# A change to a kernel

A Trainium2 kernel in Tile. Each change is traced through the code before it is run; then its result is given, and at the end why.

## The inputs

From the reference program:

~~~python
D_MODEL = 2048
BATCH = 1
SEQ = 256
DEPTH = 2
GRID_W = 64
CTX_LEN = 256
EPS = 1e-6
NA_HEADS = 16
NA_HEAD_DIM = 128
NA_WIDTH = NA_HEADS * NA_HEAD_DIM
NA_KH = 8
NA_KW = 16
SSD_HEAD_DIM = 64
SSD_WIDTH = D_MODEL
SSD_HEADS = SSD_WIDTH // SSD_HEAD_DIM
SSD_GROUPS = 8
SSD_HPG = SSD_HEADS // SSD_GROUPS
SSD_STATE = 128
SSD_CONV = 5
SSD_CHUNK = 128
SSD_XBC = SSD_WIDTH + 2 * SSD_GROUPS * SSD_STATE
SC_WIDTH = D_MODEL
SC_CONV = 3
MIX_WIDTH = NA_WIDTH + SSD_WIDTH
COL_Q = 0
COL_GATE_A = COL_Q + NA_WIDTH
COL_Z = COL_GATE_A + NA_WIDTH
COL_K = COL_Z + SSD_WIDTH
COL_V = COL_K + NA_WIDTH
COL_XBC = COL_V + NA_WIDTH
COL_DT = COL_XBC + SSD_XBC
EVEN_IN = COL_DT + 2 * SSD_HEADS
ODD_IN = 4 * SC_WIDTH
N_EVEN = (DEPTH + 1) // 2
N_ODD = DEPTH // 2
kernel_name = 'hybrid_natten_ssd_shortconv_dit'
_drawn_inputs = setup_inputs
def setup_inputs(seed: int = 0) -> dict:
    key = jax.random.key(seed)
    ks = jax.random.split(key, 21)
    nrm = jax.random.normal
    dt0 = jnp.exp(jax.random.uniform(ks[11], (N_EVEN, 2, SSD_HEADS), minval=float(np.log(1e-3)), maxval=float(np.log(1e-1))))
    return {
        'x': nrm(ks[0], (BATCH, SEQ, D_MODEL), jnp.float32),
        'c': nrm(ks[1], (BATCH, D_MODEL), jnp.float32),
        'ctx': nrm(ks[2], (BATCH, CTX_LEN, D_MODEL), jnp.float32),
        'c_ctx': nrm(ks[3], (D_MODEL,), jnp.float32),
        'ada_w': nrm(ks[4], (DEPTH, D_MODEL, 3 * D_MODEL), jnp.float32) * (0.5 * D_MODEL ** -0.5),
        'ada_b': nrm(ks[5], (DEPTH, 3 * D_MODEL), jnp.float32) * 0.02,
        'norm_g': 1.0 + 0.05 * nrm(ks[6], (DEPTH, D_MODEL), jnp.float32),
        'na_ssd_w_in': nrm(ks[7], (N_EVEN, D_MODEL, EVEN_IN), jnp.float32) * D_MODEL ** -0.5,
        'ssd_conv_w': nrm(ks[8], (N_EVEN, SSD_CONV, SSD_XBC), jnp.float32) * SSD_CONV ** -0.5,
        'ssd_conv_b': nrm(ks[9], (N_EVEN, SSD_XBC), jnp.float32) * 0.02,
        'ssd_a_log': jnp.log(jax.random.uniform(ks[10], (N_EVEN, 2, SSD_HEADS), minval=1.0, maxval=16.0)),
        'ssd_dt_bias': dt0 + jnp.log(-jnp.expm1(-dt0)),
        'ssd_d': 1.0 + 0.1 * nrm(ks[12], (N_EVEN, SSD_HEADS), jnp.float32),
        'ssd_norm_g': 1.0 + 0.05 * nrm(ks[13], (N_EVEN, SSD_WIDTH), jnp.float32),
        'q_norm_g': 1.0 + 0.05 * nrm(ks[14], (N_EVEN, NA_HEAD_DIM), jnp.float32),
        'k_norm_g': 1.0 + 0.05 * nrm(ks[15], (N_EVEN, NA_HEAD_DIM), jnp.float32),
        'na_rpb': nrm(ks[16], (N_EVEN, NA_HEADS, 2 * NA_KH - 1, 2 * NA_KW - 1), jnp.float32) * 0.1,
        'na_ssd_w_out': nrm(ks[17], (N_EVEN, MIX_WIDTH, D_MODEL), jnp.float32) * MIX_WIDTH ** -0.5,
        'sc_w_in': nrm(ks[18], (N_ODD, D_MODEL, ODD_IN), jnp.float32) * D_MODEL ** -0.5,
        'sc_conv_w': nrm(ks[19], (N_ODD, SC_CONV, SC_WIDTH), jnp.float32) * SC_CONV ** -0.5,
        'sc_w_out': nrm(ks[20], (N_ODD, SC_WIDTH, D_MODEL), jnp.float32) * SC_WIDTH ** -0.5,
    }
def setup_inputs(seed=0):
    import zlib
    import numpy as np
    out = dict(_drawn_inputs(seed))
    spreads = {}
    factors = {'ctx': 3.036,
     'ssd_conv_b': 8.0,
     'ssd_d': 7.602,
     'ssd_norm_g': 4.706,
     'q_norm_g': 8.0,
     'k_norm_g': 8.0,
     'na_rpb': 64.0}
    for name, (base, spread) in spreads.items():
        noise = np.random.default_rng([zlib.crc32(name.encode()), seed]).standard_normal(out[name].shape)
        drawn = base * np.exp(spread * noise) if base else spread * noise
        out[name] = jnp.asarray(drawn.astype(out[name].dtype))
    for name, factor in factors.items():
        out[name] = (out[name] * factor).astype(out[name].dtype)
    return out
~~~

## The kernel

This version passes the check below. Parts that the changes do not touch are left out, as marked.

~~~python
from collections import defaultdict, deque
from contextlib import ExitStack
import concourse.bass as bass
import concourse.tile as tile
from concourse import mybir
from concourse._compat import with_exitstack
F32 = mybir.dt.float32
F32R = mybir.dt.float32r
AF = mybir.ActivationFunctionType
ALU = mybir.AluOpType
AX = mybir.AxisListType
D = 2048
KB = 16
EPS = 1e-6
COL_Q, COL_G, COL_Z, COL_K, COL_V, COL_X = 0, 2048, 4096, 6144, 8192, 10240
COL_B, COL_C, COL_DT = 12288, 13312, 14336
_off = {}
_n = 0
for _name, _w in (("c", 16), ("cc", 16), ("g0", 16), ("ab0", 48), ("g1", 16), ("ab1", 48), ("cw", 160), ("cb", 32),
                  ("sg", 16), ("qg", 1), ("kg", 1), ("scw", 48), ("dtb", 1), ("alog", 1), ("dcol", 16)):
    _off[_name] = (_n, _n + _w)
    _n += _w
NSMALL, NFIRST = _n, 96
_coff = {}
_n = 0
for _name, _w in (("ident", 128), ("sel", 2), ("mhalf", 32), ("strip", 640), ("mask", 64)):
    _coff[_name] = (_n, _n + _w)
    _n += _w
NCONST, CFIRST = _n, 162
class Plan:
    NAMES = {"PE": "PE", "DVE": "DVE", "Activation": "ACT", "Pool": "POOL", "SP": "SP"}
    RATE = 270.0
    def __init__(self):
        self.t = dict.fromkeys(("PE", "DVE", "ACT", "POOL", "SP"), 0.0)
        self.w, self.r, self.last = defaultdict(float), defaultdict(float), defaultdict(float)
        self.dma = 0.0
        self.pool = (0.0, 0.0)
    def keys(self, ap):
        a, n = ap.ap, ap.tensor.name
        if type(ap.tensor).__name__ == "Tile" and not n.startswith("dram"):
            lo = ap.offset % a[0][0] if a[0][0] else ap.offset
            hi = lo + sum(abs(s) * (c - 1) for s, c in a[1:])
            return [(n, u) for u in range(lo // 128, hi // 128 + 1)]
        if n.startswith("in_") or n.startswith("out_"):
            return []
        hi = ap.offset + sum(abs(s) * (c - 1) for s, c in a)
        return [(n, u) for u in range(ap.offset // 256, hi // 256 + 1)]
    def ready(self, aps):
        return max((self.w[k] for a in aps for k in self.keys(a)), default=0.0)
    @staticmethod
    def size(a):
        n = 1
        for _, c in a.ap[1:]:
            n *= c
        return n
# ... lines 56 to 78 left out
    def psum(aps):
        return any(a.tensor.name.startswith("bank") for a in aps)
    def add(self, b):
        i = b.ins
        e, op = self.NAMES[str(i.engine).split(".")[-1]], i.opcode
        ins = [x.bass_ap for x in i.ins if hasattr(x, "bass_ap")]
        outs = [x.bass_ap for x in i.outs if hasattr(x, "bass_ap")]
        ki, ko = [k for a in ins for k in self.keys(a)], [k for a in outs for k in self.keys(a)]
        s = self.t[e]
        for k in ki:
            s = max(s, self.w[k] + 60)
        for k in ko:
            s = max(s, 0.0 if e == "PE" else self.w[k] + 60, self.r[k] + 60)
        if op == "DMACopy":
            n = 4
            for _, c in outs[0].ap:
                n *= c
            self.t[e] = s + 450
            if e == "SP":
                self.dma = max(self.dma, s + 1000) + n / self.RATE
                done = free = self.dma + 1000
            else:
                done = free = max(self.dma, s + 1000) + n / self.RATE + 2500
        else:
            d, lat = self.cost(e, op, i, ins, outs)
            if e == "DVE" and not self.psum(ins + outs) and self.pool[0] <= s < self.pool[1]:
                s = self.pool[1]
            if e == "POOL":
                self.pool = (s, s + d)
            self.t[e] = s + d
            free, done = s + d, s + d + lat
        for k in ki:
            self.r[k] = max(self.r[k], free)
            self.last[k[0]] = max(self.last[k[0]], free)
        for k in ko:
            self.w[k] = done
            self.last[k[0]] = max(self.last[k[0]], done)
        return b
class Task:
    def __init__(self, gen, tmps=0, halves=0):
        self.gen, self.tmps, self.halves, self.cond, self.on = gen, tmps, halves, None, False
@with_exitstack
def kernel_body(ctx: ExitStack, tc, x, cx, ada_w, ada_b, w_in, w_out, sc_in, sc_out, rpb, small, const,
                       strict, rows, out):
    nc = tc.nc
    PS = bass.MemoryType.PSUM
    sb = ctx.enter_context(tc.tile_pool(name="sb", bufs=1))
    pj = ctx.enter_context(tc.tile_pool(name="pj", bufs=1, space=PS))
    dr = ctx.enter_context(tc.tile_pool(name="dr", bufs=1, space=bass.MemoryType.DRAM))
    ctx.enter_context(tc.manual_schedule())
    V, S, G, T, DMA = nc.vector, nc.scalar, nc.gpsimd, nc.tensor, nc.sync
    DMA2 = nc.scalar
    plan = Plan()
    E = plan.add
    def st(shape, tag, dt=F32, name=None):
        return sb.tile(list(shape), dt, tag=tag, name=name or tag, bufs=1)
    def drt(shape, name):
        return dr.tile(list(shape), F32, name="dram_" + name)
    NTMP, NHALF, NRAW, NW = 10, 9, 5, 3
    free_t = [st([128, 512], f"tmp{k}") for k in range(NTMP)]
    free_h = [st([128, 256], f"half{k}") for k in range(NHALF)]
    free_b = [pj.tile([128, 512], F32, tag=f"bank{k}", name=f"bank{k}", bufs=1) for k in range(8)]
    free_r = [st([128, 1024], f"raw{k}") for k in range(NRAW)]
    WH = [st([128, 1024], f"wH{k}", F32R) for k in range(NW)]
    WL = [st([128, 1024], f"wL{k}", F32R) for k in range(NW)]
    KT, QT, Vt, gt = st([128, 4, 512], "KT", F32R), st([128, 4, 256], "QT", F32R), st([128, 4, 512], "Vt"), st([128, 4, 256], "gt")
    KL, QL = st([128, 4, 512], "KL", F32R), st([128, 4, 256], "QL", F32R)
    sz, xtm, yi = st([128, 4, 256], "sz"), st([128, 2, 512], "xtm"), st([128, 4, 256], "yi")
    PT = [st([128, 4, 256], f"PT{k}") for k in range(2)]
    spare = [t.rearrange("p a b -> p (a b)") for t in (PT[0], PT[1], xtm, yi)]
    free_r += spare
    spare_names = {t.tensor.name for t in spare}
    def take(pool):
        b = min(pool, key=lambda a: plan.last[a.tensor.name])
        pool[:] = [a for a in pool if a is not b]
        return b
    tmp, half, raw_ = (lambda: take(free_t)), (lambda: take(free_h)), (lambda: take(free_r))
    two = lambda ap: ap.rearrange("p (a b) -> p a b", a=2)
    four = lambda ap: ap.rearrange("p (a b) -> p a b", a=4)
    def mm(o, l, r, start, stop):
        E(T.matmul(o, l, r, start=start, stop=stop, skip_group_check=True))
    def turn(o, i):
        k = i.shape[0]
        E(T.transpose(o, i, ident if k == 128 else ident[:k, :k]))
    urgent, side, back = [], [], []
    got = set()
    HOR = ((urgent, 4500.0), (side, 2500.0), (back, 1500.0))
    budget = [NTMP, NHALF]
    reserve = [0]
    def spawn(q, gen, tmps=0, halves=0):
        q.append(Task(gen, tmps, halves))
    def cap(task, tmps, halves):
        budget[0] += task.tmps - tmps
        budget[1] += task.halves - halves
        task.tmps, task.halves = tmps, halves
    def begin(task):
        if task.on:
            return True
        if task.tmps > budget[0] or task.halves > budget[1]:
            return False
        budget[0] -= task.tmps
        budget[1] -= task.halves
        task.on = True
        run(None, task)
        return True
    def run(q, task):
        while True:
            try:
                task.cond = next(task.gen)
            except StopIteration:
                cap(task, 0, 0)
                task.cond = "end"
                return
            if task.cond[0] != "cap":
                return
            cap(task, *task.cond[1:])
    def grow(task):
        _, t, h = task.cond
        if t - task.tmps > budget[0] or h - task.halves > budget[1]:
            return False
        cap(task, t, h)
        return True
    def may(task, hor, isurg):
        eng, aps, nb = task.cond
# ... lines 203 to 225 left out
    def sweep(q):
        q[:] = [t for t in q if t.cond != "end"]
    hold = [False]
    halfsplit = []
    def pump():
        splits_try()
        again = True
        while again:
            again = False
            for q, hor in HOR[:2] if hold[0] else HOR:
# ... lines 236 to 247 left out
                if again:
                    break
    def force(ok, qs=(urgent, side)):
        pump()
        while not ok():
            best = None
            for q in qs:
                for task in list(q):
# ... lines 256 to 260 left out
                    eng, f, nb = task.cond
                    if eng in ("if", "grow"):
                        if not (f() if eng == "if" else f - task.tmps <= budget[0] and nb - task.halves <= budget[1]):
                            continue
                        when_ = 0.0
                    else:
                        if len(free_b) < nb:
                            continue
                        when_ = max(plan.t["ACT" if eng == "AQ" else eng], plan.ready(f))
                    if best is None or when_ < best[0]:
                        best = (when_, q, task)
            if best is None:
                raise RuntimeError("nothing to emit: " + str([(k, t.on, t.cond if t.cond is None else t.cond[0],
                                   t.gen.__name__) for k, q in enumerate((urgent, side, back)) for t in q]) + str(budget)
                                   + str(len(free_b)))
            if best[2].cond[0] == "grow":
                grow(best[2])
            run(best[1], best[2])
            sweep(best[1])
            pump()
    def banks(n):
        force(lambda: len(free_b) >= n)
        return [take(free_b) for _ in range(n)]
    def bank():
        return take(free_b)
    def give(pool, *bs):
        pool.extend(bs)
    W_ = lambda eng, *aps, nb=0: (eng, aps, nb)
    when = lambda f: ("if", f, 0)
    sm = st([128, NSMALL], "small")
    E(DMA.dma_start(sm[:, :NFIRST], small[:, :NFIRST]))
    cs_ = st([128, NCONST], "const")
    E(DMA.dma_start(cs_[:, :CFIRST], const[:, :CFIRST]))
    P_ = lambda n: sm[:, _off[n][0]:_off[n][1]]
    C_ = lambda n: cs_[:, _coff[n][0]:_coff[n][1]]
    ident, strip, mask, mhalf = C_("ident"), C_("strip"), C_("mask"), C_("mhalf")
    U, ONES, L = strip[:, 128:256], strip[:, 256:384], strip[:, 384:512]
    loads, wq = deque(), deque()
    pos = dict(load=0, split=0, use=0)
    RAW, HL = {}, {}
    onload = {}
    later = deque()
    started = [False]
    ngem = [0]
    def issue():
        while (loads or later) and (free_r or (loads and callable(loads[0]))):
            if loads and callable(loads[0]):
                loads.popleft()()
                continue
            if later and (not loads or (ngem[0] < loads[0][7] and len(RAW) - ngem[0] >= 5 - loads[0][7])):
                kind, key, w, r0, nb, c0, n = later.popleft()
                ngem[0] += 1
# ... lines 313 to 322 left out
    def weight(w, r0, nb, c0, n):
        loads.append(("w", nw[0], w, r0, nb, c0, n, room[0]))
        nw[0] += 1
    lows = deque()
    def split():
        k = pos["split"]
        raw, v = RAW.pop(k)
        nb, n = v.shape[1], v.shape[2]
        if n == 64:
            while lows:
                low_part()
            W = WH[k % NW].rearrange("p (b c) -> p b c", b=nb)
# ... lines 335 to 341 left out
        H = WH[k % NW][:, :nb * n].rearrange("p (b c) -> p b c", b=nb)
# ... lines 343 to 346 left out
    def low_part():
        k, H, Lo, v, raw = lows.popleft()
        E(V.tensor_tensor(out=Lo, in0=v, in1=H.bitcast(F32), op=ALU.subtract))
        HL[k] = (H, Lo)
        give_raw(raw)
        issue()
    def lows_try():
        while lows and not hold[0] and plan.ready([lows[0][1]]) <= max(plan.t["PE"], plan.t["DVE"]) + 200:
            low_part()
# ... lines 356 to 359 left out
        def rest():
            E(V.tensor_tensor(out=Lo[:, b], in0=v[:, b], in1=H[:, b].bitcast(F32), op=ALU.subtract))
            if b:
                RAW.pop(0)
                HL[0] = (H, Lo)
                pos["split"] += 1
                give_raw(raw)
                issue()
        halfsplit.append(rest)
    def splits_try():
        if hold[0]:
            return
        lows_try()
        while pos["split"] < pos["use"] + NW and pos["split"] in RAW:
            if plan.ready([RAW[pos["split"]][1]]) > max(plan.t["PE"], plan.t["ACT"]) + 300:
                return
            split()
            lows_try()
    def use(ahead=0):
        k = pos["use"] + ahead
        while pos["split"] <= k:
            while pos["split"] not in RAW:
                issue()
                if pos["split"] not in RAW:
                    force(lambda: pos["split"] in RAW, (urgent, side, back))
            split()
        while k not in HL:
            low_part()
        splits_try()
        return HL.pop(k)
    def used():
        pos["use"] += 1
        splits_try()
    def q_ada(j, *parts):
        for part, base in ((0, 2048), (1, 0)):
            if parts and part not in parts:
                continue
            for q in range(4):
                loads.append(("a", ("ada", j, part, q), ada_w[0], q * 512, 4, base + j * 256, 256, 2))
    def q_proj(w, c0, nc_, rows=D):
        room[0] = 2 if w is w_in and c0 >= COL_K else 1
        nb = 1024 // nc_
        for r0 in range(0, rows, nb * 128):
            weight(w, r0, nb, c0, nc_)
    def give_raw(raw):
        if not (spare_names and started[0] and raw.tensor.name in spare_names):
            free_r.append(raw)
    def later_loads():
        started[0] = True
        free_r[:] = [a for a in free_r if a.tensor.name not in spare_names]
        for n in range(16):
            lay = 0 if n < 4 else 1
            c0 = 4096 + n * 512 if n < 4 else (n - 4) * 512
            for k in range(8):
                later.append(("g", ("gem", n, k), ada_w[lay], k * 256, 2, c0, 512))
    CK, CV, CQ, CG = (lambda a: COL_K + a * 512), (lambda a: COL_V + a * 512), (lambda a: a * 512), (lambda a: COL_G + a * 512)
# ... lines 416 to 419 left out
    E(V.scalar_tensor_tensor(out=cth, in0=cth, scalar=1.0, in1=sm[:, 0:32], op0=ALU.add, op1=ALU.mult))
    csil = st([128, 32], "csil")
    E(V.tensor_scalar(out=csil, in0=cth, scalar1=0.5, scalar2=None, op0=ALU.mult))
    E(V.tensor_copy(cpad[:, :, 0], csil[:, 0:16]))
    E(V.tensor_copy(cpad[:, :, 1], csil[:, 16:32]))
    def w_seg(j, *cs):
        for c in cs:
            weight(w_in, j * 256, 2, c(0), 512)
# ... lines 428 to 456 left out
        for ip in order:
# ... lines 458 to 465 left out
    def rstd(o, s, n, eps, w):
        E(V.tensor_scalar(out=o, in0=s, scalar1=1.0 / n, scalar2=eps, op0=ALU.mult, op1=ALU.add))
        E(G.tensor_tensor(out=o, in0=o, in1=mhalf[:, :w], op=ALU.pow))
    XS = {}
    ssq = st([128, 16], "ssq")
    def x_load(t):
        src = x if t < 2 else cx
        r0 = (t % 2) * 128
        for q in range(4):
            xt = st([128, 512], f"hH{4 * t + q}", name=f"xs{4 * t + q}")
            E(DMA.dma_start(xt, src[r0:r0 + 128, q * 512:(q + 1) * 512]))
            XS[4 * t + q] = xt
# ... lines 478 to 481 left out
    E(V.tensor_scalar(out=bs1, in0=P_("ab0")[:, 16:32], scalar1=1.0, scalar2=None, op0=ALU.add))
# ... lines 483 to 497 left out
        E(V.tensor_reduce(out=rx[:, t:t + 1], in_=ssq[:, 4 * t:4 * t + 4], axis=AX.X, op=ALU.add))
# ... lines 499 to 520 left out
    def x_gen(c):
        ts = (2 * c, 2 * c + 1)
        for t in ts:
            yield from x_norm(t)
            if c:
                yield from x_pair(0, (t,))
        for k2 in range(c, KB // 2):
            yield from x_pair(k2, ts)
    hH, hL = [None] * KB, [None] * KB
    def mm_act(ps, actH, actL, H, Lo, first, last):
        for t in range(len(ps)):
            tt = slice(t * 128, (t + 1) * 128)
            o = ps[t][:, :H.shape[-1]]
            mm(o, actH[:, tt], H, first, False)
            mm(o, actH[:, tt], Lo, False, False)
            mm(o, actL[:, tt], H, False, last)
            pump()
    def mm_ws(ps, actH, actL, H, Lo, n, first, last):
        for b in range(H.shape[-1] // 128):
            bb = slice(b * 128, (b + 1) * 128)
            if n == 512:
                o, f = ps[b], first
            else:
                o, f = ps[b // 2][:, (b % 2) * 256:(b % 2) * 256 + 256], first and b % 2 == 0
            mm(o, H[:, bb], actH[:, :n], f, False)
            mm(o, H[:, bb], actL[:, :n], False, False)
            mm(o, Lo[:, bb], actH[:, :n], False, last)
            if n == 512 or b % 2:
                pump()
    def mm_both(ps, act, H, Lo, first, last):
        for b, o in enumerate(ps):
            bb = slice(b * 128, (b + 1) * 128)
            mm(o, H[:, bb], act, first, False)
            mm(o[:, :256], Lo[:, bb], act[:, :256], False, last)
            if b % 2:
                pump()
    def chunk(kb0, kind, ps, first, last, lhs=None):
        H, Lo = use()
        nb = H.shape[1]
# ... lines 560 to 570 left out
    free_rows = [0]
    def proj(nc_, kind, ps, nxt, leave=False):
        nb = 1024 // nc_
        for kb in range(0, KB, nb):
            if kb + 2 * nb >= KB:
                reserve[0] = nxt
            chunk(kb, kind, ps, kb == 0, kb + nb >= KB)
            if leave:
                free_rows[0] = kb + nb
        reserve[0] = 0
# ... lines 581 to 649 left out
    bias = [st([128, 3, 256], f"bias{k}") for k in range(2)]
# ... lines 651 to 654 left out
    def part_gen(j, key, t, o, p):
        yield when(lambda: j == 0 or ("part", j - 1, key, t) in got)
        yield W_("ACT" if j == 0 else "DVE", p)
        if j == 0:
            E(S.copy(o, p))
        else:
            E(V.tensor_tensor(out=o, in0=o, in1=p, op=ALU.add))
        give(free_b, p)
        got.add(("part", j, key, t))
# ... lines 664 to 718 left out
    def rows_(j, key, t, ps, HLo, first, last):
        for k in range(2):
            kb = 2 * j + k
            tt = slice(t * 128, (t + 1) * 128)
            mm(ps, hH[kb][:, tt], HLo[0][:, k], first and k == 0, False)
            mm(ps, hL[kb][:, tt], HLo[0][:, k], False, False)
            mm(ps, hH[kb][:, tt], HLo[1][:, k], False, last and k == 1)
            pump()
    pars = {"K": parK, "V": parV}
    def kv(j, key, t, HLo):
        ps, = banks(1)
        rows_(j, key, t, ps, HLo, True, True)
        spawn(urgent, part_gen(j, key, t, pars[key][t], ps))
    def b_part(j):
        H, Lo = use()
        for k in range(2):
            mm_ws(psB0, hH[2 * j + k], hL[2 * j + k], H[:, k], Lo[:, k], 512, j == 0 and k == 0, j == 7 and k == 1)
        used()
    for j in range(8):
# ... lines 738 to 761 left out
        else:
# ... lines 763 to 770 left out
            b_part(j)
    force(lambda: all(("part", 7, key, t) in got for key in "KV" for t in range(4)), (urgent,))
    got.add(("V", 0))
    cwh = st([128, 160], "cwh")
    E(V.tensor_scalar(out=cwh, in0=P_("cw"), scalar1=0.5, scalar2=None, op0=ALU.mult))
    cbh = st([128, 32], "cbh")
    E(V.tensor_scalar(out=cbh, in0=P_("cb"), scalar1=0.5, scalar2=None, op0=ALU.mult))
    scwh = st([128, 48], "scwh")
    E(V.tensor_scalar(out=scwh, in0=P_("scw"), scalar1=0.5, scalar2=None, op0=ALU.mult))
    gqk = st([128, 1], "gqk")
    E(V.scalar_tensor_tensor(out=gqk, in0=P_("qg"), scalar=float(128 ** -0.5), in1=P_("kg"), op0=ALU.mult, op1=ALU.mult))
    rpbs = drt([16, 64, 320], "rpbs")
    E(DMA.dma_start(rpbs, bass.AP(tensor=rpb.tensor, offset=76, ap=[[465, 16], [0, 64], [1, 320]])))
    dcol = P_("dcol")
    for b_ in bias:
        E(G.memset(b_[:, 2, :], 0.0))
    mixd = drt([32, 128, 256], "mixd")
    def put_mix(i, o):
        yield W_("AQ", o)
        E(DMA2.dma_start(mixd[i], o))
        give(free_h, o)
        written.add(i)
    written = set()
    attn = [0]
    def kq_gen(key, a, ps, nt, stat, dst, low, banked):
        for t in range(nt):
            yield W_("ACT", ps[t])
            jk = tmp()
            for h in range(4):
                E(S.activation(jk[:, h * 128:h * 128 + 128], ps[t][:, h * 128:h * 128 + 128], AF.Square,
                               accum_out=stat[:, 4 * t + h:4 * t + h + 1]))
            give(free_t, jk)
        yield W_("DVE", stat)
        rstd(stat[:, :4 * nt], stat[:, :4 * nt], 128, EPS, 4 * nt)
        kns = {}
        def norm(t):
            kn = kns[t] = tmp()
            E(V.tensor_tensor(out=four(kn), in0=ps[t].rearrange("p (h d) -> p h d", h=4),
                              in1=stat[:, 4 * t:4 * t + 4].unsqueeze(2).to_broadcast([128, 4, 128]), op=ALU.mult))
            if banked:
                give(free_b, ps[t])
        for t in range(nt):
            yield W_("DVE", stat)
            norm(t)
        yield when(lambda: not (attn[0] < 8 * (a if key else 0)))
        for t in range(nt):
            yield W_("PE", kns[t], nb=1)
            pt = bank()
            for h in range(4):
                turn(pt[:, h * 128:(h + 1) * 128], kns[t][:, h * 128:(h + 1) * 128])
            o = slice(t * 128, (t + 1) * 128)
            yield W_("ACT", pt)
            if key == "K":
                give(free_t, kns[t])
                E(S.copy(dst[:, :, o], four(pt)))
                yield W_("DVE", dst[:, :, o])
                E(V.tensor_tensor(out=low[:, :, o], in0=four(pt), in1=dst[:, :, o].bitcast(F32), op=ALU.subtract))
            else:
                E(S.mul(dst[:, :, o], four(pt), gqk))
                yield W_("DVE", dst[:, :, o])
                E(V.scalar_tensor_tensor(out=low[:, :, o], in0=four(pt), scalar=gqk, in1=dst[:, :, o].bitcast(F32),
                                         op0=ALU.mult, op1=ALU.subtract))
                give(free_t, kns[t])
            give(free_b, pt)
        got.add((key, a))
    def v_gen(a, ps):
        yield when(lambda: not (attn[0] < 8 * a))
        for t in range(4):
            yield W_("ACT", ps[t])
            E(S.copy(Vt[:, t, :], ps[t]))
            give(free_b, ps[t])
        got.add(("V", a))
    def silu2_gen(key, a, ps, dst, ok):
        yield when(lambda: ok())
        for b in range(2):
            yield W_("ACT", ps[b])
            th = tmp()
            E(S.activation(th, ps[b], AF.Tanh, scale=0.5))
            yield W_("DVE", th)
            E(V.scalar_tensor_tensor(out=dst[:, 2 * b:2 * b + 2, :].rearrange("p b c -> p (b c)"), in0=th, scalar=1.0,
                                     in1=ps[b], op0=ALU.add, op1=ALU.mult))
            give(free_t, th)
            give(free_b, ps[b])
        got.add((key, a))
    b0 = rpbs[0, :, :]
    s4s = [st([128, 8], f"s4_{k}") for k in range(4)]
    def head_gen(a, h):
        hd = 4 * a + h
        bt, s4, P = bias[hd % 2], s4s[hd % 4], PT[hd % 2]
        yield when(lambda: hd < 2 or ("pv", hd - 2) in got)
        yield W_("SP")
        for r in range(4):
            E(DMA.dma_start(bt[64 * (r % 2):64 * (r % 2) + 64, r // 2, :].rearrange("p (a b) -> p a b", a=4),
                            bass.AP(tensor=b0.tensor, offset=b0.offset + hd * 64 * 320 + (7 - r) * 31 - 61,
                                    ap=[[319, 64], [31, 4], [1, 64]])))
        yield W_("DVE", bt)
        bv = bt[:, 0:2, :].rearrange("p q (r c) -> p (q r) c", c=64)
        E(V.tensor_tensor(out=bv, in0=bv, in1=mask.unsqueeze(1).to_broadcast([128, 8, 64]), op=ALU.add))
        sps = {}
        def score(qt):
            ps = bank()
            o = slice(qt * 128, (qt + 1) * 128)
            mm(ps, QT[:, h, o], KT[:, h, :], True, False)
            mm(ps, QT[:, h, o], KL[:, h, :], False, False)
            mm(ps, QL[:, h, o], KT[:, h, :], False, True)
            return ps
        def top(qt, ps):
            sp = sps[qt] = tmp()
            E(V.tensor_tensor_reduce(out=two(sp), in0=two(ps), in1=bt[:, 1:3, :] if qt else bt[:, 0::2, :], scale=1.0,
                                     scalar=-3.0e38, op0=ALU.add, op1=ALU.max, accum_out=s4[:, qt:qt + 1]))
            give(free_b, ps)
            E(V.tensor_scalar(out=s4[:, 2 + qt:3 + qt], in0=s4[:, qt:qt + 1], scalar1=-1.0, scalar2=None, op0=ALU.mult))
            yield W_("ACT", sp, s4)
            E(S.activation(sp, sp, AF.Exp, bias=s4[:, 2 + qt:3 + qt], scale=1.0, accum_out=s4[:, 4 + qt:5 + qt]))
        def scale_(qt):
            sp = sps[qt]
            E(V.reciprocal(s4[:, 6 + qt:7 + qt], s4[:, 4 + qt:5 + qt]))
            E(V.tensor_scalar(out=sp, in0=sp, scalar1=s4[:, 6 + qt:7 + qt], scalar2=0.5, op0=ALU.mult, op1=ALU.mult))
        def trans(qt):
            pt = bank()
            for kt in range(4):
                turn(pt[:, kt * 128:(kt + 1) * 128], sps[qt][:, kt * 128:(kt + 1) * 128])
            give(free_t, sps[qt])
            return pt
        yield when(lambda: ("K", a) in got and ("Q", a) in got)
        yield ("grow", 2, 0)
        yield W_("PE", KL[:, h, :], QL[:, h, :], nb=1)
        p0 = score(0)
        yield W_("DVE", p0)
        yield from top(0, p0)
        yield W_("PE", nb=1)
        p1 = score(1)
        yield W_("DVE", p1)
        yield from top(1, p1)
        yield W_("DVE", sps[0])
        scale_(0)
        yield W_("DVE", sps[1])
        scale_(1)
        for qt in range(2):
            yield W_("PE", sps[qt], nb=1)
            pt = trans(qt)
            yield W_("ACT", pt)
            E(S.copy(P[:, :, qt * 128:(qt + 1) * 128], four(pt)))
            give(free_b, pt)
        yield ("cap", 0, 0)
        yield when(lambda: ("V", a) in got and ("G", a) in got)
        yield ("grow", 0, 1)
        yield W_("PE", P, Vt, nb=1)
        po = bank()
        for kt in range(4):
            mm(po[:, :256], Vt[:, kt, h * 128:(h + 1) * 128], P[:, kt, :], kt == 0, kt == 3)
        got.add(("pv", hd))
        yield W_("DVE", po)
        o = half()
        E(V.tensor_tensor(out=o, in0=po[:, :256], in1=gt[:, h, :], op=ALU.mult))
        give(free_b, po)
        attn[0] += 2
        yield from put_mix(hd, o)
    dtl, csl, wst, wl = st([128, 2, 64], "dtl"), st([128, 2, 64], "csl"), st([128, 2, 64], "wst"), st([128, 64], "wl")
    ncs, ebc = st([128, 2, 64], "ncs"), st([128, 64], "ebc")
    csr, exr = drt([64, 256], "csr"), drt([64, 256], "exr")
    def dt_gen(ps):
        f, b = slice(0, 32), slice(32, 64)
        per = lambda ap: ap.unsqueeze(1).to_broadcast([128, 4, 64])
        tt, rw = tmp(), half()
        E(DMA.dma_start(rw[:, :128], rows[0].partition_broadcast(128)))
        yield W_("ACT", ps)
        E(S.copy(tt, ps))
        give(free_b, ps)
        yield W_("PE", tt, nb=1)
        pt = bank()
# ... lines 942 to 946 left out
        e, s = tt[:, :256], tt[:, 256:]
        v4 = four(vm)
        p4 = four(pt)
        E(S.copy(v4, p4[:, :, 64:]))
        yield W_("DVE", vm)
        E(V.tensor_tensor(out=v4, in0=p4[:, :, :64], in1=v4, op=ALU.add))
        give(free_b, pt)
        E(V.tensor_tensor(out=v4, in0=v4, in1=per(rw[:, :64]), op=ALU.add))
# ... lines 955 to 957 left out
        E(S.activation(e, e, AF.Exp, scale=-1.0))
        yield W_("DVE", tt)
        E(V.tensor_scalar(out=s, in0=e, scalar1=2.0, scalar2=None, op0=ALU.add))
        E(V.reciprocal(s, s))
        yield W_("DVE", tt)
        E(V.tensor_tensor(out=s, in0=s, in1=e, op=ALU.mult))
        E(V.tensor_tensor(out=s2, in0=s, in1=s, op=ALU.mult))
        E(V.tensor_scalar(out=e, in0=s2, scalar1=1.0 / 17, scalar2=None, op0=ALU.mult))
# ... lines 966 to 969 left out
        E(V.scalar_tensor_tensor(out=e, in0=e, scalar=1.0, in1=s, op0=ALU.add, op1=ALU.mult))
        E(V.tensor_scalar(out=vf, in0=vf, scalar1=0.0, scalar2=None, op0=ALU.max))
        E(V.scalar_tensor_tensor(out=vf, in0=e, scalar=2.0, in1=vf, op0=ALU.mult, op1=ALU.add))
        E(V.scalar_tensor_tensor(out=four(s2m), in0=v4, scalar=-1.0, in1=per(rw[:, 64:128]), op0=ALU.mult, op1=ALU.mult))
# ... lines 974 to 994 left out
        E(V.tensor_scalar(out=ncs, in0=csl, scalar1=-1.0, scalar2=None, op0=ALU.mult))
# ... lines 996 to 999 left out
        E(V.tensor_tensor(out=wl[:, f], in0=wl[:, f], in1=dtm[:, 0, f], op=ALU.mult))
        E(V.tensor_tensor(out=wl[:, b], in0=wl[:, b], in1=dtm[:, 1, b], op=ALU.mult))
        E(V.tensor_tensor(out=wst, in0=wst, in1=dtm[:, 2:4, :], op=ALU.mult))
# ... lines 1003 to 1021 left out
        E(S.activation(acc_, p3, AF.Identity, bias=cbh[:, ch:ch + 1], scale=cwh[:, 64 + ch:64 + ch + 1]))
# ... lines 1023 to 1032 left out
    def conv_end(acc_, th, o):
        E(V.scalar_tensor_tensor(out=o, in0=th, scalar=1.0, in1=acc_, op0=ALU.add, op1=ALU.mult))
# ... lines 1035 to 1062 left out
    def make_c(s, ps):
        yield when(lambda: not (ssd_done[0] < 2 * s))
        for i in range(2):
            ac, th = half(), half()
            c3, t3 = ac.rearrange("p (s t) -> p s t", s=1), th.rearrange("p (s t) -> p s t", s=1)
            yield from conv(ps[:, i * 256:(i + 1) * 256], 24 + 2 * s + i, 1, c3, t3)
            conv_end(c3, t3, Cl[:, i:i + 1, :])
            give(free_h, ac, th)
        give(free_b, ps)
        got.add(("C", s))
# ... lines 1073 to 1154 left out
    def group_gen(s, gi):
# ... lines 1156 to 1162 left out
        CB = tmp()
# ... lines 1164 to 1210 left out
        py = bank()
# ... lines 1212 to 1232 left out
        E(V.tensor_tensor(out=sqs[0], in0=sqs[0], in1=sqs[1], op=ALU.add))
# ... lines 1234 to 1243 left out
        E(V.tensor_scalar(out=r2, in0=pst[:, 0:2], scalar1=1.0 / 256, scalar2=4 * EPS, op0=ALU.mult, op1=ALU.add))
        give(free_b, pst)
        E(G.tensor_tensor(out=r2, in0=r2, in1=mhalf[:, :2], op=ALU.pow))
# ... lines 1247 to 1268 left out
    def do_g(a, nxt):
        psG = banks(2)
        proj(512, 256, psG, nxt)
        spawn(urgent, silu2_gen("G", a, psG, gt, lambda: attn[0] >= 8 * a and (a or ("K", 0) in got)), 1)
    def do_ssd(s, nxt):
        if s:
            psB = banks(2)
            proj(256, 512, psB, 1)
            spawn(urgent, make_b(s, psB), 3)
        psC, = banks(1)
        proj(256, 256, [psC], 4)
        spawn(urgent, make_c(s, psC), 0, 2)
        psX = banks(4)
        proj(512, 512, psX, 2)
        for gi in range(2):
            spawn(urgent, make_x(s, gi, psX[2 * gi:2 * gi + 2]), 3)
        psZ = banks(2)
        proj(512, 256, psZ, nxt)
        spawn(urgent, silu2_gen("Z", s, psZ, sz, lambda: ssd_done[0] >= 2 * s and ("K", 0) in got), 1)
        for gi in range(2):
            spawn(side, group_gen(s, gi), 4, 4)
# ... lines 1290 to 1294 left out
    for k in range(2):
        W, _ = use()
        for kb in range(8 * k, 8 * k + 8):
            mm(psD, W[:, kb - 8 * k], hH[kb], kb == 0, False)
            mm(psD, W[:, kb - 8 * k], hL[kb], False, kb == KB - 1)
            pump()
        used()
    spawn(urgent, dt_gen(psD), 1, 3)
    do_ssd(0, 2)
    def do_qk(a, nxt):
        psQ = banks(2)
        proj(512, "act", psQ, 4)
        spawn(urgent, kq_gen("Q", a, psQ, 2, statq, QT, QL, True), 2)
        psK = banks(4)
        proj(512, "act", psK, nxt)
        spawn(urgent, kq_gen("K", a, psK, 4, statk, KT, KL, True), 4)
        for h in range(4):
            spawn(side, head_gen(a, h))
    def do_gv(a, nxt):
        do_g(a, 4)
        psV = banks(4)
        proj(512, "act", psV, nxt, a == 3)
        spawn(urgent, v_gen(a, psV))
    for a in range(1, 3):
        do_qk(a, 2)
        do_gv(a, 2)
        do_ssd(a, 2)
    do_qk(3, 2)
    do_ssd(3, 2)
    mH = [None] * 32
    def mix_gen(ip):
        yield when(lambda: 2 * ip in written and 2 * ip + 1 in written and free_rows[0] > (2 * ip + 1) % 16)
        yield W_("AQ", mixd[2 * ip:2 * ip + 2])
        mx = tmp()
        m3 = two(mx)
        E(DMA2.dma_start(m3, mixd[2 * ip:2 * ip + 2].rearrange("b p c -> p b c")))
        yield W_("ACT", mx)
        for j in range(2):
            i = 2 * ip + j
            hl = st([128, 2, 256], f"hH{i}" if i < 16 else f"hL{i - 16}", F32R, name=f"mix{i}")
            E(S.copy(hl[:, 0], m3[:, j]))
            E(V.tensor_tensor(out=hl[:, 1], in0=m3[:, j], in1=hl[:, 0].bitcast(F32), op=ALU.subtract))
            mH[i] = hl
        give(free_t, mx)
    def mixes(k):
        for ip in order[k::3]:
            yield from mix_gen(ip)
    for k in range(3):
        spawn(urgent, mixes(k), 1)
    do_gv(3, 4)
    done = []
# ... lines 1346 to 1348 left out
    at = [0]
    def res_gen(k, c0, ps):
        cols = slice(c0, c0 + 512)
        yield when(lambda: n_back[0] >= 3)
        yield W_("SP", mrow[0:1])
        g2 = []
        for t in range(2):
            yield when(lambda: at[0] >= 9 + 3 * t or k in passed)
            gb, xr = tmp(), tmp()
            E(DMA.dma_start(gb, mrow[0, cols].partition_broadcast(128)))
            E(DMA.dma_start(xr, x[t * 128:(t + 1) * 128, cols]))
            g2.append((gb, xr))
        for t in range(2):
            gb, xr = g2[t]
            yield when(lambda: x1 and (k in passed or ("rows", k, t) in got))
            yield W_("DVE", ps[t], gb)
            E(V.tensor_tensor(out=gb, in0=ps[t], in1=gb, op=ALU.mult))
# ... lines 1366 to 1368 left out
            if t:
                got.add(("x1", k))
            yield W_("ACT", x1[t][:, cols])
            E(S.activation(xr, x1[t][:, cols], AF.Square, accum_out=ss1[:, t, k:k + 1]))
            give(free_t, gb, xr)
            got.add(("sq", k, t))
        done.append(k)
    A1 = st([128, KB], "A1")
    S1 = M1[:, 0]
    r1 = st([128, 2], "r1")
    h1 = {}
    rb1 = []
    late = [PT[0][:, k, :] for k in range(4)] + [PT[1][:, k, :] for k in range(4)] + \
        [xtm[:, k // 2, (k % 2) * 256:(k % 2) * 256 + 256] for k in range(4)] + [yi[:, k, :] for k in range(4)]
    held = {}
    def turn_gen():
        yield when(lambda: n_back[0] >= 11.5 and attn[0] == 32 and ssd_done[0] == 8)
        E(V.scalar_tensor_tensor(out=A1, in0=M1[:, 1], scalar=1.0, in1=P_("g1"), op0=ALU.add, op1=ALU.mult))
        for kp in range(0, KB, 2):
            yield when(lambda: ("x1", kp // 4) in got and (kp < 8 or len(passed) == 4))
            yield W_("PE", x1[0][:, kp * 128:(kp + 2) * 128], x1[1][:, kp * 128:(kp + 2) * 128], nb=1)
            pt = bank()
            for b in range(2):
                for t in range(2):
                    turn(pt[:, b * 256 + t * 128:b * 256 + (t + 1) * 128], x1[t][:, (kp + b) * 128:(kp + b + 1) * 128])
            if kp == 14:
                keep_up(8)
                yield when(lambda: ("sq", 3, 1) in got)
            for b in range(2):
                kb = kp + b
                if kp < 8 or kp == 14:
                    yield W_("ACT", pt)
                    E(S.activation(late[kb], pt[:, b * 256:(b + 1) * 256], AF.Copy, scale=A1[:, kb:kb + 1]))
                else:
                    held[kb] = pt
                got.add(("turn", kb))
            if kp < 8 or kp == 14:
                give(free_b, pt)
    def keep_up(n):
        pt = bank()
        for _ in range(n):
            turn(pt[:, :128], ident)
        give(free_b, pt)
    s3 = st([128, 2], "s3")
    def norm_gen():
        yield when(lambda: all(("sq", k, 1) in got for k in range(3)))
        yield W_("DVE", ss1)
        E(V.tensor_reduce(out=s3, in_=ss1[:, :, 0:3], axis=AX.X, op=ALU.add))
        E(V.tensor_scalar(out=s3, in0=s3, scalar1=D * EPS, scalar2=None, op0=ALU.add))
        dg = half()
        rb = None
        for t in range(2):
            dt_ = dg[:, t * 128:(t + 1) * 128]
            yield when(lambda: ("sq", 3, t) in got)
            yield W_("DVE", ss1[:, t])
            r = r1[:, t:t + 1]
# ... lines 1425 to 1441 left out
        def low(kb):
            E(V.scalar_tensor_tensor(out=hls[kb][:, 1], in0=late[kb], scalar=S1[:, kb:kb + 1], in1=hls[kb][:, 0].bitcast(F32),
                                     op0=ALU.add, op1=ALU.subtract))
            hL[kb] = hls[kb][:, 1]
            h1[kb] = hls[kb].rearrange("p a b -> p (a b)")
# ... lines 1447 to 1472 left out
    NTAIL = 13
# ... lines 1474 to 1476 left out
        for ip in range(16):
# ... lines 1478 to 1527 left out
    def ordered(k, gen):
        yield when(lambda: seq[0] == k)
        yield from gen
        seq[0] += 1
    def both(p, o=None):
        yield W_("ACT", p)
        o = half() if o is None else o
        E(S.copy(o, p[:, 256:]))
        yield W_("DVE", o)
        E(V.tensor_tensor(out=o, in0=p[:, :256], in1=o, op=ALU.add))
        give(free_b, p)
        return o
    def cg_gen(i, ps):
        for b in range(4):
            yield from both(ps[b], cg[:, b, :])
# ... lines 1543 to 1557 left out
    def bg_gen(i, ps):
        for b in range(4):
            bg = yield from both(ps[b])
            yield W_("DVE", bg, v[:, b, :])
            E(V.tensor_tensor(out=v[:, b, :], in0=bg, in1=v[:, b, :], op=ALU.mult))
            give(free_h, bg)
# ... lines 1564 to 1587 left out
    def fin_gen(n, ps):
# ... lines 1589 to 1593 left out
        for t in range(2):
# ... lines 1595 to 1601 left out
            E(DMA.dma_start(out[t * 128:(t + 1) * 128, cols], o))
            give(free_t, o)
        give(free_t, gb)
    for n in range(4):
        if n == 1:
            force(lambda: n_back[0] >= 15, (urgent, back))
        ps = banks(2)
        for kb in range(0, KB, 2):
            force(lambda: y2[kb + 1] is not None)
            chunk(kb, "act", ps, kb == 0, kb == KB - 2, lambda i: (y2[i][:, 0], y2[i][:, 1]))
        spawn(urgent, fin_gen(n, ps), 3)
    force(lambda: not urgent, (urgent,))
_INS = ['x', 'cx', 'ada_w', 'ada_b', 'w_in', 'w_out', 'sc_in', 'sc_out', 'rpb', 'small', 'const', 'strict', 'rows']
def kernel(**inputs):
    import numpy as np
    import concourse.bacc as bacc
    from concourse.bass_utils import run_bass_kernel_spmd
    f = lambda n: np.asarray(inputs[n])
    chan = lambda v: np.asarray(v).reshape(-1, 128).T
    def col(v):
        o = np.zeros((128, 1), np.float32)
        o[:v.size, 0] = v.ravel()
        return o
    small = np.concatenate([
        chan(f('c')), chan(f('c_ctx')), chan(f('norm_g')[0]), chan(f('ada_b')[0]), chan(f('norm_g')[1]), chan(f('ada_b')[1]),
        chan(f('ssd_conv_w')[0]), chan(f('ssd_conv_b')[0]), chan(f('ssd_norm_g')[0]), col(f('q_norm_g')), col(f('k_norm_g')),
        chan(f('sc_conv_w')[0]), col(f('ssd_dt_bias')), col(f('ssd_a_log')),
        chan(np.repeat(f('ssd_d')[0], 64))], axis=1)
    j = np.arange(128)
    qc, kc = j % 64, np.arange(64)
    start = np.clip(qc - 8, 0, 48)
    ok = (kc[None] >= start[:, None]) & (kc[None] < start[:, None] + 16)
    one = lambda m: m.astype(np.float32)
    le, lt = one(j[:, None] <= j[None]), one(j[:, None] < j[None])
    z, o = np.zeros((128, 128), np.float32), np.ones((128, 128), np.float32)
    const = np.concatenate([
        np.eye(128, dtype=np.float32), one((j[:, None] % 32) == np.arange(2)[None]), np.full((128, 32), -0.5, np.float32),
        z, le, o, le.T, z, np.where(ok, 0, -1e30).astype(np.float32)], axis=1)
    strict = np.stack([lt.T, lt], axis=1)
    arr = {
        'x': f('x')[0], 'cx': f('ctx')[0], 'ada_w': f('ada_w'), 'ada_b': f('ada_b'), 'w_in': f('na_ssd_w_in')[0],
        'w_out': f('na_ssd_w_out')[0], 'sc_in': f('sc_w_in')[0], 'sc_out': f('sc_w_out')[0], 'rpb': f('na_rpb')[0],
        'small': small, 'const': const, 'strict': strict,
        'rows': np.concatenate([f('ssd_dt_bias')[0].reshape(1, 64), f('ssd_a_log')[0].reshape(1, 64)], axis=1)}
    nc = bacc.Bacc("TRN2", target_bir_lowering=False, num_devices=1, dynamic_dma_scratch_size=1024)
    arrays, args = {}, []
    for n in _INS:
        a = np.ascontiguousarray(arr[n])
        arrays[f"in_{n}"] = a
        args.append(nc.dram_tensor(f"in_{n}", a.shape, mybir.dt.from_np(a.dtype), kind="ExternalInput").ap())
    args.append(nc.dram_tensor("out_0", (256, D), F32, kind="ExternalOutput").ap())
# ... lines 1653 to 1657 left out
~~~

## The check

Each version is built for the chip and then run in the instruction-level simulator with its race detector on. The run must end, and the outputs must be finite and agree with the reference within bounds. A version can fail by a data race, a semaphore race, a deadlock, NaN or inf, wrong values, a read of memory that it has not written, or a refusal by the build. The simulator fills memory that was never written with NaN and refuses most reads of bytes that still belong to an earlier tile. Tile gives a tile its slot at its first write; tiles of one tag take their slots in the order in which the code first writes them, while other ready work may be reordered; a deadlock over slots is found when the kernel is built. The race detector takes semaphore waits and drains, with what follows from them, as order. Queue order serves between TensorE's matmuls and transposes, except in the row-tile case below; on another engine it does not order a compute instruction's write after an earlier compute instruction's read, whatever the distance. It also counts as data races, when nothing orders them, two engines on one PSUM bank and 32-partition quadrant, reads included; two matmuls from different row tiles of one tiling mode into one bank and quadrant; and two Pool instructions in which different Q7 cores both read or both write the same 16 partitions, the cores being counted from each operand's start partition. A wait on an engine's compute instruction covers its earlier compute instructions. Most reads of SBUF or PSUM bytes last written under another tensor's name are refused, padding included.

## Change 1, to the kernel above

~~~diff
--- before.py
+++ after.py
@@ -23,7 +23,7 @@
 NSMALL, NFIRST = _n, 96
 _coff = {}
 _n = 0
-for _name, _w in (("ident", 128), ("sel", 2), ("mhalf", 32), ("strip", 640), ("mask", 64)):
+for _name, _w in (("ident", 128), ("sel", 2), ("mhalf", 32), ("strip", 384), ("mask", 64)):
     _coff[_name] = (_n, _n + _w)
     _n += _w
 NCONST, CFIRST = _n, 162
@@ -134,7 +134,7 @@
         return sb.tile(list(shape), dt, tag=tag, name=name or tag, bufs=1)
     def drt(shape, name):
         return dr.tile(list(shape), F32, name="dram_" + name)
-    NTMP, NHALF, NRAW, NW = 10, 9, 5, 3
+    NTMP, NHALF, NRAW, NW = 9, 9, 5, 3
     free_t = [st([128, 512], f"tmp{k}") for k in range(NTMP)]
     free_h = [st([128, 256], f"half{k}") for k in range(NHALF)]
     free_b = [pj.tile([128, 512], F32, tag=f"bank{k}", name=f"bank{k}", bufs=1) for k in range(8)]
@@ -294,7 +294,7 @@
     P_ = lambda n: sm[:, _off[n][0]:_off[n][1]]
     C_ = lambda n: cs_[:, _coff[n][0]:_coff[n][1]]
     ident, strip, mask, mhalf = C_("ident"), C_("strip"), C_("mask"), C_("mhalf")
-    U, ONES, L = strip[:, 128:256], strip[:, 256:384], strip[:, 384:512]
+    U, ONES, L = strip[:, 0:128], strip[:, 128:256], strip[:, 256:384]
     loads, wq = deque(), deque()
     pos = dict(load=0, split=0, use=0)
     RAW, HL = {}, {}
@@ -785,7 +785,17 @@
     for b_ in bias:
         E(G.memset(b_[:, 2, :], 0.0))
     mixd = drt([32, 128, 256], "mixd")
+    mH = [None] * 32
     def put_mix(i, o):
+        if free_rows[0] > i % 16:
+            yield W_("ACT", o)
+            hl = st([128, 2, 256], f"hH{i}" if i < 16 else f"hL{i - 16}", F32R, name=f"mix{i}")
+            E(S.copy(hl[:, 0], o))
+            yield W_("DVE", hl[:, 0])
+            E(V.tensor_tensor(out=hl[:, 1], in0=o, in1=hl[:, 0].bitcast(F32), op=ALU.subtract))
+            mH[i] = hl
+            give(free_h, o)
+            return
         yield W_("AQ", o)
         E(DMA2.dma_start(mixd[i], o))
         give(free_h, o)
@@ -853,10 +863,11 @@
             give(free_b, ps[b])
         got.add((key, a))
     b0 = rpbs[0, :, :]
+    PHL, VHL = [], [st([128, 4, 128], f"V{k}", F32R) for k in "HL"]
     s4s = [st([128, 8], f"s4_{k}") for k in range(4)]
     def head_gen(a, h):
         hd = 4 * a + h
-        bt, s4, P = bias[hd % 2], s4s[hd % 4], PT[hd % 2]
+        bt, s4 = bias[hd % 2], s4s[hd % 4]
         yield when(lambda: hd < 2 or ("pv", hd - 2) in got)
         yield W_("SP")
         for r in range(4):
@@ -906,19 +917,34 @@
         scale_(0)
         yield W_("DVE", sps[1])
         scale_(1)
+        yield when(lambda: hd < 1 or ("pv", hd - 1) in got)
+        if not PHL:
+            PHL.extend(st([128, 4, 256], f"PT{k}", F32R, name=f"P{'HL'[k]}") for k in range(2))
+        PH, PL = PHL
         for qt in range(2):
+            o = slice(qt * 128, (qt + 1) * 128)
             yield W_("PE", sps[qt], nb=1)
             pt = trans(qt)
             yield W_("ACT", pt)
-            E(S.copy(P[:, :, qt * 128:(qt + 1) * 128], four(pt)))
+            E(S.copy(PH[:, :, o], four(pt)))
+            yield W_("DVE", PH[:, :, o])
+            E(V.tensor_tensor(out=PL[:, :, o], in0=four(pt), in1=PH[:, :, o].bitcast(F32), op=ALU.subtract))
             give(free_b, pt)
         yield ("cap", 0, 0)
         yield when(lambda: ("V", a) in got and ("G", a) in got)
         yield ("grow", 0, 1)
-        yield W_("PE", P, Vt, nb=1)
+        yield W_("ACT", Vt)
+        VH, VL = VHL
+        vh = Vt[:, :, h * 128:(h + 1) * 128]
+        E(S.copy(VH, vh))
+        yield W_("DVE", VH)
+        E(V.tensor_tensor(out=VL, in0=vh, in1=VH.bitcast(F32), op=ALU.subtract))
+        yield W_("PE", PL, VL, nb=1)
         po = bank()
         for kt in range(4):
-            mm(po[:, :256], Vt[:, kt, h * 128:(h + 1) * 128], P[:, kt, :], kt == 0, kt == 3)
+            mm(po[:, :256], VH[:, kt], PH[:, kt, :], kt == 0, False)
+            mm(po[:, :256], VH[:, kt], PL[:, kt, :], False, False)
+            mm(po[:, :256], VL[:, kt], PH[:, kt, :], False, kt == 3)
         got.add(("pv", hd))
         yield W_("DVE", po)
         o = half()
@@ -1321,16 +1347,19 @@
         do_ssd(a, 2)
     do_qk(3, 2)
     do_ssd(3, 2)
-    mH = [None] * 32
     def mix_gen(ip):
-        yield when(lambda: 2 * ip in written and 2 * ip + 1 in written and free_rows[0] > (2 * ip + 1) % 16)
-        yield W_("AQ", mixd[2 * ip:2 * ip + 2])
+        pair = (2 * ip, 2 * ip + 1)
+        yield when(lambda: all(i in written or mH[i] is not None for i in pair) and free_rows[0] > (2 * ip + 1) % 16)
+        pair = [i for i in pair if mH[i] is None]
+        if not pair:
+            return
+        i0, n = pair[0], len(pair)
+        yield W_("AQ", mixd[i0:i0 + n])
         mx = tmp()
         m3 = two(mx)
-        E(DMA2.dma_start(m3, mixd[2 * ip:2 * ip + 2].rearrange("b p c -> p b c")))
+        E(DMA2.dma_start(m3[:, :n], mixd[i0:i0 + n].rearrange("b p c -> p b c")))
         yield W_("ACT", mx)
-        for j in range(2):
-            i = 2 * ip + j
+        for j, i in enumerate(pair):
             hl = st([128, 2, 256], f"hH{i}" if i < 16 else f"hL{i - 16}", F32R, name=f"mix{i}")
             E(S.copy(hl[:, 0], m3[:, j]))
             E(V.tensor_tensor(out=hl[:, 1], in0=m3[:, j], in1=hl[:, 0].bitcast(F32), op=ALU.subtract))
@@ -1378,11 +1407,14 @@
     r1 = st([128, 2], "r1")
     h1 = {}
     rb1 = []
-    late = [PT[0][:, k, :] for k in range(4)] + [PT[1][:, k, :] for k in range(4)] + \
+    late = [None] * 8 + \
         [xtm[:, k // 2, (k % 2) * 256:(k % 2) * 256 + 256] for k in range(4)] + [yi[:, k, :] for k in range(4)]
     held = {}
     def turn_gen():
         yield when(lambda: n_back[0] >= 11.5 and attn[0] == 32 and ssd_done[0] == 8)
+        for k in range(2):
+            pt = st([128, 4, 256], f"PT{k}", name=f"late{k}")
+            late[4 * k:4 * k + 4] = [pt[:, q, :] for q in range(4)]
         E(V.scalar_tensor_tensor(out=A1, in0=M1[:, 1], scalar=1.0, in1=P_("g1"), op0=ALU.add, op1=ALU.mult))
         for kp in range(0, KB, 2):
             yield when(lambda: ("x1", kp // 4) in got and (kp < 8 or len(passed) == 4))
@@ -1633,10 +1665,10 @@
     ok = (kc[None] >= start[:, None]) & (kc[None] < start[:, None] + 16)
     one = lambda m: m.astype(np.float32)
     le, lt = one(j[:, None] <= j[None]), one(j[:, None] < j[None])
-    z, o = np.zeros((128, 128), np.float32), np.ones((128, 128), np.float32)
+    o = np.ones((128, 128), np.float32)
     const = np.concatenate([
         np.eye(128, dtype=np.float32), one((j[:, None] % 32) == np.arange(2)[None]), np.full((128, 32), -0.5, np.float32),
-        z, le, o, le.T, z, np.where(ok, 0, -1e30).astype(np.float32)], axis=1)
+        le, o, le.T, np.where(ok, 0, -1e30).astype(np.float32)], axis=1)
     strict = np.stack([lt.T, lt], axis=1)
     arr = {
         'x': f('x')[0], 'cx': f('ctx')[0], 'ada_w': f('ada_w'), 'ada_b': f('ada_b'), 'w_in': f('na_ssd_w_in')[0],
~~~

### Trace

1. Hunks in order.
   - `strip` goes from 640 to 384 columns.
   - NTMP goes from 10 to 9.
   - U, ONES and L are re-indexed.
   - `mH` moves up, and `put_mix` gains a direct path into tags hH{i}/hL{i-16}.
   - New tiles VH and VL appear, F32R [128,4,128].
   - Heads share PH/PL under tags PT0/PT1, with a new wait on `("pv", hd-1)`.
   - The PV product becomes three F32R matmuls per kt.
   - `mix_gen` handles one or two blocks.
   - `late` gets new F32 tiles under PT0/PT1.
   - The host `const` array drops both zero blocks.

2. Constants. The host now concatenates 128+2+32+128+128+128+64 = 610 columns. The table gives 128+2+32+384+64 = 610. The first load still ends at CFIRST = 162, before `strip`. U = strip[0:128] = le, ONES = strip[128:256] = ones, L = strip[256:384] = le.T, which are the matrices held before. A direct use of `strip` in omitted lines cannot be seen. The printed definitions agree.

3. Space per partition. VH and VL add 2 × 4·128·4 = 4096 bytes. One tmp removes 2048 and `const` removes 256·4 = 1024. Growth is 1024 bytes. PH, PL and late0/late1 are 4096 bytes each, the size of the tag they reuse. The full total cannot be formed because tiles are hidden, so no space fault follows from what is printed.

4. PT0 and PT1 change owner. Does a reader of the old names remain? The old tiles served as raw weight buffers through `spare`; `later_loads` removes them from `free_r`, and `give_raw` does not return them. PH is first written in head 0 after `("K", 0)` and `("Q", 0)` are in `got`. Weights are consumed in order, so earlier raw blocks have been split by then. PL now takes PT1 at head 0 instead of head 1, still behind the Q projection. In the first trip `PHL` is empty and both tiles are made; later heads reuse them. The old allocation has no later printed access: `late` no longer slices PT[0] or PT[1].

5. Can head 1 overwrite PH while head 0 still needs it? Heads interleave by generator, so emission order matters. Head 0 writes PH and PL, then may yield on V. Head 1 stops at `hd < 1 or ("pv", hd - 1) in got`, and `got.add(("pv", hd))` follows the twelve matmuls. Head 1's copy is thus emitted after head 0's reads, and Tile adds the write-after-read wait. A middle head, 7, waits for pv 6 and the last, 15, for pv 14. VH and VL are written beyond the same gate, so one gate covers all four buffers.

6. Are PH and PL completely written? qt = 0 writes columns 0:128 of all four blocks and qt = 1 writes 128:256, in both tiles. The transpose bank is read by ACT and then by DVE; the DVE subtraction depends on PH from ACT, so the two do not meet in one bank. The DVE input pair is one PSUM and one SBUF tensor, which is allowed. `give(free_b, pt)` comes after both reads.

7. The product. `VH[:, kt]` is [128 keys, 128 dims], `PH[:, kt, :]` is [128 keys, 256 queries]; the output is [128, 256], half of one bank. Start is true only at kt = 0 on VH·PH, and stop is on the last VL·PH. By the Trainium skill's PSUM page, the first matmul clears the bank's bits and the rest accumulate; no other group is open in this bank. Dropping VL·PL loses only a second-order term, as `score` already does. Every operand is F32R written as F32R.

8. Vt lifetime. `v_gen(a)` waits until `attn[0]` is at least 8a, and `attn[0] += 2` follows the Vt copies and the product. All reads by group a−1's heads are emitted before the next V overwrites. This holds.

9. Direct mixing. At i = 5 with `free_rows[0]` = 6, hH5 is retired: the V projection for a = 3 sets `free_rows[0] = kb + nb` after each chunk, and it is the last projection of this input. For i = 21 the tag is hL5, freed at the same point. Both halves of `hl` are written, and `give(free_h, o)` follows both reads. The value only rises, so the test cannot become stale across yields.

10. Can a block be created twice or lost? `put_mix` ends with either `written.add(i)` or `mH[i] = hl`. `mix_gen` waits until each member has one of them, then drops those already in `mH`. With pair (4, 5), 4 in DRAM and 5 direct: i0 = 4, n = 1, it loads mixd[4:5] into m3[:, :1] and makes mix4 only. With none left it returns before taking a tmp. A direct block in progress is in neither set, so the pair keeps waiting. Omitted consumers index `mH` as before.

11. Budget. Head h+1 now retains two tmps while waiting for pv(h). At a = 3, `do_ssd(3)` precedes `do_gv(3)`, so head 13 can retain two of nine throughout that section. Groups need 4, make_b 3 and each make_x 3. Two such makers plus the head give 8, leaving 1 for an unstarted group: could that close a cycle? It needs group (2, ·) unstarted at that time. Earlier, Q and K of a = 3 may hold 6, leaving 3, so groups wait but heads can grow by 2, finish, and bring `attn` to 24. Whether makers begin before groups depends on `may`, `pump`, and the caps inside make_x and group_gen, which are left out. This is a possible scheduling stop, not one proved by printed lines. Head h enters the side queue before h+1, so the new pv wait does not itself reverse order.

12. Late tiles. `turn_gen` waits for `attn[0] == 32`, after all sixteen products are emitted. late0 and late1 then take PT0 and PT1, and `late` is mutated in place. Each `late[kb]` for kb < 8 is fully written by the activation before `low(kb)` in the intended sequence; `got.add(("turn", kb))` marks it. The remaining entries still use xtm and yi.

13. Weighing. Data movement, names and operand rules close. The riskiest new access is the shared PH/PL, closed by the wait on `("pv", hd - 1)`. The residual concern is the nine-tmp budget with a head holding two, undecided by visible code. The forecast is a pass, with a stalled build as the main alternative.

Verdict before the run: it passes the check (chance of passing: 73 in 100).

### Result

The version passed the check. It also gave the right result on a Trainium2 chip.

## Why change 1 passed

A near version deadlocked:

~~~text
DeadlockException: Deadlock detected!
Tile PH0_1963 (needed by I-2325, InstTensorCopy from kernel.py::926) is waiting for a slot of tag 'PT0' of pool 'sb' (bufs=1); all of that tag's slots are held by PT0_112.
If the tiles on a line above must be live at the same time, raise bufs= for their tag or give some of them another tag.
  line 1683, in kernel: with tile.TileContext(nc) as tc:
~~~

From that version to this one (the hunks that bear on the fault; 5 others are left out):

~~~diff
--- before.py
+++ after.py
@@ -864,9 +864,9 @@
         got.add((key, a))
     b0 = rpbs[0, :, :]
+    PHL, VHL = [], [st([128, 4, 128], f"V{k}", F32R) for k in "HL"]
     s4s = [st([128, 8], f"s4_{k}") for k in range(4)]
     def head_gen(a, h):
         hd = 4 * a + h
         bt, s4 = bias[hd % 2], s4s[hd % 4]
-        PH, PL = (st([128, 4, 256], f"PT{k}", F32R, name=f"P{'HL'[k]}{hd}") for k in range(2))
         yield when(lambda: hd < 2 or ("pv", hd - 2) in got)
         yield W_("SP")
@@ -919,4 +919,7 @@
         scale_(1)
         yield when(lambda: hd < 1 or ("pv", hd - 1) in got)
+        if not PHL:
+            PHL.extend(st([128, 4, 256], f"PT{k}", F32R, name=f"P{'HL'[k]}") for k in range(2))
+        PH, PL = PHL
         for qt in range(2):
             o = slice(qt * 128, (qt + 1) * 128)
@@ -1409,9 +1408,12 @@
     h1 = {}
     rb1 = []
-    late = [PT[0][:, k, :] for k in range(4)] + [PT[1][:, k, :] for k in range(4)] + \
+    late = [None] * 8 + \
         [xtm[:, k // 2, (k % 2) * 256:(k % 2) * 256 + 256] for k in range(4)] + [yi[:, k, :] for k in range(4)]
     held = {}
     def turn_gen():
         yield when(lambda: n_back[0] >= 11.5 and attn[0] == 32 and ssd_done[0] == 8)
+        for k in range(2):
+            pt = st([128, 4, 256], f"PT{k}", name=f"late{k}")
+            late[4 * k:4 * k + 4] = [pt[:, q, :] for q in range(4)]
         E(V.scalar_tensor_tensor(out=A1, in0=M1[:, 1], scalar=1.0, in1=P_("g1"), op0=ALU.add, op1=ALU.mult))
         for kp in range(0, KB, 2):
~~~

The place most easily broken is the second ownership of tags `PT0` and `PT1`, each with `bufs=1`. The new tile `PH` can take `PT0` only once the original `PT[0]` has had its last access. The code decides this: `late = [None] * 8 + ...` no longer slices `PT`, and `turn_gen` makes `late0` and `late1` under the same tags after `attn[0] == 32`. The original tiles then serve only as raw weight buffers, which `later_loads` and `give_raw` retire. The owners follow one another: raw buffer, `PH`/`PL`, late tile.

The near version kept `late = [PT[0][:, k, :] ...]`. `turn_gen` writes those slices after every head's product, so `PT0_112` stayed live past the heads. The message matches: `PH0_1963` waits for tag `PT0`, "held by PT0_112". A tile's slot is released only after all its accessors, which is the builder's rule as the message shows it. The late access comes after the head copies that need the slot, so the cycle closes. The near version's tiles per head and its lack of the `VHL` tiles also differ, but the message does not concern them.

In the kernel before the change, heads and `late` used the same `PT` tiles under one name, so no new tile asked for the slot. Sharing one `PH`/`PL` among heads is kept in order by the wait on `("pv", hd - 1)`.

The trace in hindsight. The forecast was right. Steps 4 and 12 decided it: "`late` no longer slices PT[0] or PT[1]" and the late tiles come only at `attn[0] == 32`, after 16 heads at 2 each. Step 13 named the shared `PH`/`PL`, closed by the `("pv", hd - 1)` wait, as the riskiest access instead, while the near run shows the slot handover was the fragile one. Step 11 rested on left-out lines (`may`, `pump`, maker caps); the pass settles that the nine-tmp budget does not stall this build. Step 4's account of when raw use ends, step 10's consumers of `mH` and step 12's order at `low(kb)` also leaned on left-out lines; the pass and the correct chip result bear them out.

To carry over. When a new tile takes over the tag of a `bufs=1` tile, search for every later access to the old tile, including slices stored in lists such as `late`. Under `tc.manual_schedule()`, where such an access comes after the new tile's first write on the same engine, move it to a newly made tile, raise `bufs=` or give one of the two tiles another tag.
